# A change to a kernel

A Trainium2 kernel in raw Bass. Each change is traced through the code before it is run; then its result is given, and at the end why.

## The inputs

From the reference program:

~~~python
D_MODEL = 1024
BATCH = 1
SEQ = 256
DEPTH = 2
N_HEADS = 8
N_KV_HEADS = 2
HEAD_DIM = 64
Q_PER_KV = N_HEADS // N_KV_HEADS
ATTN_WIDTH = N_HEADS * HEAD_DIM
KV_WIDTH = N_KV_HEADS * HEAD_DIM
N_BRANCH = 3
CMP_LEN = 32
CMP_STRIDE = 16
CMP_HIDDEN = 128
SEL_LEN = 64
SEL_TOPK = 16
N_LOCAL_SEL = 2
WINDOW = 512
Q_BLOCK = 64
CONV_WIDTH = D_MODEL // 2
CONV_KERNEL = 31
MIX_WIDTH = ATTN_WIDTH + CONV_WIDTH
IN_WIDTH = ATTN_WIDTH + 6 * KV_WIDTH + N_HEADS * N_BRANCH + 2 * CONV_WIDTH
ROPE_THETA = 500000.0
ROPE_DIM = HEAD_DIM // 4
D_FF = 7 * D_MODEL // 2
N_EXPERTS = 8
TOP_K = 2
MOE_BLOCK = 128
EPS = 1e-6
GRID_W = 64
CTX_LEN = 256
N_MIXERS = 4
ROPE_THETA_2 = 10000.0
NEG_INF = -1e30
Q_BLOCK_2 = 128
D_FF_2 = -(-(8 * D_MODEL) // (3 * 256)) * 256
SWA_HEADS = D_MODEL // HEAD_DIM
SWA_KV_HEADS = 4
SWA_WINDOW = 128
NA_HEADS = D_MODEL // HEAD_DIM
NA_KH = 8
NA_KW = 16
NA_QCB = 16
NA_SLAB = 2 * NA_KW
POOL_WINDOWS = (2, 4, 8, 16)
POOL_GROUPS = len(POOL_WINDOWS)
def setup_inputs(seed=0):
    out = dict(first_inputs(seed))
    for name, value in second_inputs(seed + 1).items():
        if name != "x":
            out[name + "_2"] = value
    return out
def setup_inputs(seed=0):
    import zlib
    import numpy as np
    out = dict(_drawn_inputs(seed))
    spreads = {}
    factors = {'q_norm_g': 5.591,
     'k_norm_g': 4.055,
     'cmp_pos_k': 7.355,
     'conv_ln_b': 3.106,
     'b_ada_2': 6.117,
     'g_mix_2': 8.0,
     'g_ffn_2': 3.683,
     'swa_g_q_2': 8.0,
     'swa_g_k_2': 8.0,
     'swa_sink_2': 8.0,
     'na_g_q_2': 8.0,
     'na_g_k_2': 8.0,
     'na_rpb_2': 8.0}
    for name, (base, spread) in spreads.items():
        noise = np.random.default_rng([zlib.crc32(name.encode()), seed]).standard_normal(out[name].shape)
        drawn = base * np.exp(spread * noise) if base else spread * noise
        out[name] = jnp.asarray(drawn.astype(out[name].dtype))
    for name, factor in factors.items():
        out[name] = (out[name] * factor).astype(out[name].dtype)
    return out
~~~

## The kernel

This version passes the check below. Parts that the changes do not touch are left out, as marked.

~~~python
import math
from contextlib import ExitStack
import numpy as np
import concourse.bass as bass
from concourse import mybir
F32 = mybir.dt.float32
I32 = mybir.dt.int32
U32 = mybir.dt.uint32
ALU = mybir.AluOpType
ACT = mybir.ActivationFunctionType
AX = mybir.AxisListType
P = 128
S = 256
QT = S // P
D = 1024
KC = D // P
HD = 64
EPS = 1e-6
# ... lines 19 to 29 left out
COLW = 256
SLOTS = 6
FF1, FF2 = 3584, 2816
NE = 8
CAP = 96
HALVES = ((0, 512), (2048, 384))
MOE_SLOTS = 10
# ... lines 37 to 42 left out
IN_TILE = {"q0": (0, 256), "q1": (256, 256), "kv": (512, 256), "s0": (768, 256), "s1": (1024, 256), "g": (1280, 24),
           "u0": (1304, 256), "u1": (1560, 256), "u2": (1816, 256), "u3": (2072, 256)}
QKV = ("c4 c0 c1 nx c2 x4 x0 kc x1 kx x2 q0 x3 c3 c5 q1 x5".split(),
       "x0 x1 nc x2 q0 x3 x4 q1 c4 x5 c5 x6 kx0 c6 kc0 x7 c7 x8 kx1 c8 kc1 x9 c9 c10 c11 x10 x11".split())
# ... lines 47 to 52 stand in the diff
SKW = 127
NDR = 2 * GROWS - 1
MAGIC = 12582912.0
TWO_PI = (6.28125, 0.00193500518798828125, 3.01991598196e-7)
def constant_layout():
    at, out = 0, {}
# ... lines 59 to 63 left out
def shape_constants():
    layout, width = constant_layout()
    c = np.zeros((P, width), np.float32)
    def put(name, a):
        at, n = layout[name]
# ... lines 69 to 79 left out
    col = (np.arange(S) % GW)[None, :]
# ... lines 81 to 92 left out
def free(a, dims, off=0):
    return bass.AP(tensor=a.tensor, offset=a.offset + off, ap=[list(a.ap[0])] + dims)
# ... lines 95 to 98 left out
        self.qt, self.heads, self.q, self.k, self.nk, self.kt, self.v, self.mask = qt, heads, q, k, nk, kt, v, mask
        self.chunks = chunks
# ... lines 101 to 104 left out
        self.twice = nk <= S
# ... lines 106 to 114 left out
        return sorted(range(4), key=lambda j: (self.out_at(j)[1], self.out_at(j)[0]))
# ... lines 116 to 130 left out
def swa_batches(ctx):
    out = []
    for qt in range(QT):
        for a in (0, 2, 8, 10):
            heads = both_sides(a)
# ... lines 136 to 140 left out
def na_batches():
    out = []
    for qt in range(QT):
        for g in range(4):
            heads = [4 * g + j for j in range(4)]
# ... lines 146 to 149 left out
def scalar_banks():
# ... lines 151 to 170 left out
        for item in FRONT[l]:
            scalar() if item[0] in "qs" else vector({"kv": 2, "cols": 3, "ada": 0, "cv": 0, "hq": 2}.get(item, 1))
        attend(first_batches(), conv=True)
    vector(2 + 20)
# ... lines 175 to 180 stand in the diff
        if i == 0:
# ... lines 182 to 184 left out
def build(nc, a, out):
    ctx = ExitStack()
    with ctx:
        def sb(name, shape, dt=F32):
            return ctx.enter_context(nc.sbuf_tensor(name, shape, dt))
        def sem(name):
            return ctx.enter_context(nc.semaphore(name))
# ... lines 192 to 203 left out
        hT_ready = sem("hT_ready")
# ... lines 205 to 218 left out
        params = sem("params")
# ... lines 220 to 226 stand in the diff
        prob_ready = sem("prob_ready")
# ... lines 228 to 239 left out
        heads_filled = sem("heads_filled")
        heads_squared = sem("heads_squared")
        heads_turned = sem("heads_turned")
        heads_taken = sem("heads_taken")
        heads_ready = sem("heads_ready")
# ... lines 245 to 251 left out
        root_in = sem("root_in")
# ... lines 253 to 278 left out
        rows_loaded = sem("rows_loaded")
# ... lines 280 to 291 stand in the diff
        half_done = sem("half_done")
        src_summed = sem("src_summed")
# ... lines 294 to 299 stand in the diff
        down_part = sem("down_part")
# ... lines 301 to 303 left out
        tile_used = sem("tile_used")
# ... lines 305 to 307 left out
        vector_chain = sem("vector_chain")
# ... lines 309 to 311 left out
        bank_emptied = [sem(f"bank_emptied{i}") for i in range(2)]
# ... lines 313 to 316 left out
        tile_loaded = [sem(f"tile_loaded{i}") for i in range(MOE_SLOTS)]
# ... lines 318 to 322 left out
        xc = sb("xc", [P, QT * D])
        hT = sb("hT", [P, KC * S])
        big = sb("big", [P, QT * 3072])
        bigc = sb("bigc", [P, QT * 2048])
        work = sb("work", [P, QT * D])
        prob = sb("prob", [P, 2 * 4 * 512])
# ... lines 329 to 333 left out
        gateb = sb("gateb", [P, D])
        chunks = sb("chunks", [P, 4 * S])
# ... lines 336 to 349 left out
        gain2 = sb("gain2", [P, 4 * HD])
# ... lines 351 to 359 left out
        rpb = biasb[0:16, 0:NDR * SKW]
        small = sb("small", [P, 256])
# ... lines 362 to 374 left out
        skew = nc.dram_tensor("skew_scratch", [16, GW, NDR * SKW], F32, kind="Internal").ap()
        pacc = ctx.enter_context(nc.psum_tensor("pacc", [P, 2048], F32))
# ... lines 377 to 384 left out
        def cst(name, n=P):
            at, w = layout[name]
# ... lines 387 to 391 left out
        hTv = hT[:, :].rearrange("p (k t) -> p k t", k=KC)
        hTcv = hTc.rearrange("p (k t) -> p k t", k=KC)
# ... lines 394 to 400 left out
        product = gateb[:, :].rearrange("p (r n) -> p r n", r=2)
# ... lines 402 to 413 left out
        first_products = [big[:, 1024 + 128 * i:1152 + 128 * i] for i in range(2)]
        partial = bigc[:, 1024:1280]
        gate_part = [work[:, 512 * i:512 * i + 512] for i in range(2)]
        src_sums = probT[:, :].rearrange("p (s k t) -> p s k t", s=4, k=4)
# ... lines 418 to 423 stand in the diff
        def weight_sums(i, groups):
# ... lines 425 to 448 left out
        W = {n: a[n] for n in a}
# ... lines 450 to 483 left out
        ffn2 = [("ffn", w_gu[i], w_gu[i], FF2, w_dn[i], FF2 // COLW) for i in range(2)]
        stream += swa_o + [ffn2[0]] + swa_o + [ffn2[0]]
        stream += [("tile",) + col_tile(W["na_w_qkv_2"][0], 256 * j) for j in QKV_TILES[1]]
        stream += [("tile",) + row_tile(W["na_w_o_2"][0], t) for t in range(4)] + [ffn2[1]]
# ... lines 488 to 496 stand in the diff
        moe_tiles += [("d", 0, t, 0) for t in range(DOWN_TILES)]
        moe_at = {tile: m for m, tile in enumerate(moe_tiles)}
        moe_uses = [sum(m % MOE_SLOTS == i for m in range(len(moe_tiles))) for i in range(MOE_SLOTS)]
# ... lines 500 to 505 left out
        def moe_view(tile):
            at = moe_slot[moe_at[tile] % MOE_SLOTS]
# ... lines 508 to 515 left out
        def slot_view(n, kind):
            what, w = kind
            if what == "col":
                return slot(n).rearrange("p (k n) -> p k n", k=KC)[:, :, 0:w]
            return slot(n).rearrange("p (k n) -> p k n", n=w)
        def bcast(w, off, n, rep=1):
            return rows(w, off, [[0, P]] + ([[0, rep]] if rep > 1 else []) + [[1, n]])
        loads, row_loads = [], []
        at = 0
# ... lines 525 to 544 left out
        for j, name in enumerate(("swa_g_q_2", "swa_g_k_2", "na_g_q_2", "na_g_k_2")):
            loads.append((gain2[:, 64 * j:64 * j + 64], bcast(W[name], 0, 64)))
        loads.append((sink[:, :], bcast(W["swa_sink_2"], 0, 16)))
        loads.append((router[:, :].rearrange("p (k e) -> p k e", k=KC),
# ... lines 549 to 554 stand in the diff
            seen = {} if seen is None else seen
            def due(name, k=1):
                seen[name] = seen.get(name, 0) + k
                return seen[name]
# ... lines 559 to 587 left out
        def _(sp):
# ... lines 589 to 607 left out
            for item in stream:
# ... lines 609 to 620 left out
                else:
# ... lines 622 to 624 left out
                    with sp.Fori(0, NE) as e:
                        for m, tile in enumerate(moe_tiles):
# ... lines 627 to 633 left out
                            sp.wait_ge(slot_free[i], e * moe_uses[i] + (m // MOE_SLOTS + 1))
                            sp.dma_start(moe_view(tile), src).then_inc(tile_loaded[i], 16)
                    sp.wait_ge(slot_free[6], 1 + NE * moe_uses[6])
                    sp.dma_start(xcv, W["ctx_2"][0].rearrange("(t p) n -> p t n", p=P)).then_inc(xc_loaded, 16)
# ... lines 638 to 643 left out
        def _(pool):
            for dst, src in row_loads[1::2]:
                pool.dma_start(dst, src).then_inc(rows_pool, 16)
            for dst, src in loads[1::2]:
# ... lines 648 to 654 stand in the diff
                o = e * CAP
                pool.wait_ge(y_copied, e + 1)
# ... lines 657 to 665 left out
            for q in range(QT):
                for c in range(2):
                    j = 2 * q + c
                    pool.indirect_dma_start(big[:, j * D:j * D + D], None, expert_rows,
                                            bass.IndirectOffsetOnAxis(ap=top_i[:, j:j + 1], axis=0)).then_inc(rows_back[q], 16)
            pool.wait_ge(slot_free[7], 1 + NE * moe_uses[7])
# ... lines 672 to 690 stand in the diff
                    r = 2 * b.qt + rr
                    for j in range(4):
                        src = rows(skew, (b.heads[j] * GW) * pitch + (GROWS - 1 - r) * SKW + GW - 1,
                                   [[pitch - 1, GW], [SKW, GROWS], [1, GW]])
                        dst = biasb[64 * rr:64 * rr + 64, (i % 2) * 1024 + j * S:(i % 2) * 1024 + j * S + S]
# ... lines 696 to 699 left out
        def _(pe):
# ... lines 701 to 704 left out
            def tile(kind):
                n = pos["tile"]
                pos["tile"] += 1
                pe.wait_ge(tile_loaded[n % SLOTS], 16 * (n // SLOTS + 1 + moe_loads[n % SLOTS]))
# ... lines 709 to 756 left out
            def turned_half(src, q):
                if q:
                    turn_tokens(src, q)
                pe.wait_ge(hT_ready, due("hT_ready"))
            def token_tile(w, n, src, ready=None, into=None):
                t, filled, uses, emptied = bank()
                filled = into or filled
                pe.wait_ge(emptied, uses)
                for q in range(QT):
                    if ready is not None:
                        ready(q)
                    for k in range(KC):
                        ins = pe.matmul(t[:, q * 256:q * 256 + n], src[:, k, q * P:q * P + P], w[:, k, 0:n],
                                        start=(k == 0), stop=(k == KC - 1))
                        if k == 0:
# ... lines 772 to 777 stand in the diff
                owed[0] = 1
            def behind(ins):
                if owed[0]:
                    ins.then_inc(tile_used, owed[0])
                    owed[0] = 0
                return ins
            def attention(batches, layer1=False, mods=0, beside=None, conv=None, behind_sums=False, meanwhile=None,
# ... lines 785 to 792 left out
                def turn_into(s):
# ... lines 794 to 798 left out
                    elif b:
                        pe.wait_ge(bank_emptied[b - 1], (pos["t"] - (b - 1) + 1) // 2 + 1)
                    pos["turned", b] = pos.get(("turned", b), 0) + 1
                    return turn_bank[b]
                def scores(i):
                    b = batches[i]
                    if i > b.twice:
                        pe.wait_ge(scores_taken, taken0 + i - b.twice)
# ... lines 807 to 934 left out
            def ffn(src, groups, fresh):
                n0, t0, c0, d0, _ = ffn_plan[group0[0]]
# ... lines 937 to 944 left out
                def first_group():
                    tiles = [slot_view(n0 + j, ("col", COLW)) for j in range(2)]
                    for q in range(QT):
                        turned_half(fresh, q)
                        for cc in range(2):
                            lo = (q ^ cc) * P
                            for j in range(2):
# ... lines 952 to 956 left out
                                if cc == 1 and j == 0 and q == 1:
                                    ins.then_inc(tile_used, 1)
                            if q == 1:
                                ins.then_inc(gate_up_done[cc], 1)
                def gate_up(i):
# ... lines 962 to 964 left out
                    sums = weight_sums(i, groups)
# ... lines 966 to 968 left out
                    elif i > 3:
                        pe.wait_ge(products_taken, t0 + i - 3)
                    arrived(n)
                    def product(bank_, o, left, right):
                        for k in range(4):
                            ins = pe.matmul(bank_[:, o:o + P], left(k), right(k), start=(k == 0), stop=(k == 3))
                            if i == 1 and o == 0 and bank_ is a and k == 0:
                                ins.then_inc(tile_used, 1)
                        return ins
                    product(a, 0, lambda k: w[:, k, 0:P], lambda k: half(k, 0))
                    product(a, P, lambda k: w[:, 4 + k, 0:P], lambda k: half(4 + k, 0))
# ... lines 980 to 986 stand in the diff
                    product(b, 3 * P, lambda k: sums[:, 3, k, :], lambda k: half(4 + k, 1)).then_inc(tile_used, 1)
                def down(g):
# ... lines 989 to 992 left out
                    left = {1: h[:, 0:P], 2: h[:, 3 * P:4 * P], 3: hs[:, 3, :], 4: h[:, 2 * P:3 * P],
                            5: hs[:, 0, :], 6: hs[:, 1, :], 7: hs[:, 2, :]}
                    right = {1: w[:, 0, 0:512], 2: w[:, 1, 0:512], 3: w[:, 1, 512:1024], 4: ws[:, 3, :],
                             5: ws[:, 0, :], 6: ws[:, 1, :], 7: ws[:, 2, :]}
                    if g == 0:
                        pe.wait_ge(products_taken, t0 + last - 2)
# ... lines 999 to 1002 left out
                    for m in order:
                        if m == 6:
                            pe.wait_ge(down_summed, d0 + g + 1)
                        if g == 0 and m == 6:
                            pe.wait_ge(products_taken, t0 + last - 1)
                        if g == 0 and m == 5:
                            pe.wait_ge(products_taken, t0 + last)
# ... lines 1010 to 1013 left out
                    ins.then_inc(tile_used, 1)
# ... lines 1015 to 1022 left out
            X, Y, Z = [pacc[:, 512 * i:512 * i + 512] for i in range(3)]
# ... lines 1024 to 1114 left out
            def moe_dense():
# ... lines 1116 to 1132 left out
                def blocks(e, kind, half, nth):
# ... lines 1134 to 1176 left out
            pe.wait_ge(emptied, uses)
# ... lines 1178 to 1184 stand in the diff
                    transpose(t[:, 0:n], src[:, :], n).then_inc(filled, 1)
# ... lines 1186 to 1234 left out
            def behind_experts():
                for i in range(2):
                    tiles0, weights = pos["tile"], {}
                    pos["tile"] += len(QKV_TILES[i])
                    def project(item, ready=None):
                        stream_, m = item[0], int(item[1:])
                        if m not in weights:
# ... lines 1242 to 1249 stand in the diff
                    for item in QKV[i][:-LATE[i]]:
                        if item in ("nc", "nx"):
                            for q in range(QT):
                                turn_tokens(xcv if item == "nc" else xv, q)
# ... lines 1254 to 1260 stand in the diff
                        elif i == 0:
                            pe.wait_ge(heads_ready, {"kc": 1, "kx": 5, "q0": 7, "q1": 9}[item])
# ... lines 1263 to 1266 left out
                        else:
                            pe.wait_ge(heads_ready, 10 + {"q0": 2, "q1": 4, "kx0": 7, "kc0": 8, "kx1": 11, "kc1": 12}[item])
                            if item[0] == "q":
                                turn_heads(big, 3072, 0, 16, int(item[1]))
                            elif item[1] == "x":
                                turn_heads(big, 3072, 1024, 16, int(item[2]))
# ... lines 1273 to 1278 stand in the diff
                    if i == 0:
                        pe.wait_ge(heads_ready, 10)
                        turn_heads(bigc, 1536, 0, 16)
# ... lines 1282 to 1385 left out
                    w = tile(("col", n))
# ... lines 1387 to 1480 left out
        def _(act):
            due = counter()
            act.dma_start(xv, W["x"][0].rearrange("(t p) n -> p t n", p=P)).then_inc(x_loaded, 16)
            act.dma_start(const[:, 0:P + 2 * STRIPS], W["shape_constants"][:, 0:P + 2 * STRIPS]).then_inc(ident_loaded, 16)
            for dst, src in row_loads[0::2]:
                act.dma_start(dst, src).then_inc(rows_loaded, 16)
# ... lines 1487 to 1493 left out
            def root(v):
                act.wait_ge(root_in, due("root_in"))
                act.activation(v, v, ACT.Sqrt).then_inc(root_out, 1)
            mods = [0]
            def mod_rows(count):
                for _ in range(count):
                    n, part = divmod(mods[0], KC // 2)
                    mods[0] += 1
                    if part == KC // 2 - 1:
                        act.wait_ge(mod_filled, n + 1)
                        act.activation(modrow[:, :], mod_sums, ACT.Copy).then_inc(mod_row, 1)
            def passing_bank():
                return bank_order.pop(0)
            stats = [0]
            def head_squares():
                n = stats[0]
                stats[0] += 1
                act.wait_ge(heads_filled, n + 1)
# ... lines 1512 to 1517 stand in the diff
                def take_odd(i, t_):
# ... lines 1519 to 1542 left out
                def copy_shares(i):
                    act.wait_ge(output_done, due("output_done"))
                    if batches[i].gate is None:
                        act.activation(chunks[:, 0:S], po[:, S:2 * S], ACT.Copy).then_inc(shares_copied, 1)
# ... lines 1547 to 1699 left out
            for i in range(2):
# ... lines 1701 to 1708 stand in the diff
                ffn(FF2 // COLW)
# ... lines 1710 to 1715 left out
        def _(ve):
# ... lines 1717 to 1719 left out
            chain = [0]
            def link(ins):
                chain[0] += 1
                ins.then_inc(vector_chain, 1)
                ve.wait_ge(vector_chain, chain[0])
            def go(ins):
                chain[0] += 1
                ins.then_inc(vector_chain, 1)
            def settle():
                ve.wait_ge(vector_chain, chain[0])
# ... lines 1730 to 1742 left out
            def root():
                tell(root_in)
                ve.wait_ge(root_out, due("root_out"))
# ... lines 1746 to 1820 left out
            def attention(batches, beside=None, into=hTv, conv=None, around_shares=None, meanwhile=None):
# ... lines 1822 to 1901 left out
                def result(b):
                    ve.wait_ge(output_done, due("output_done"))
                    step = b.chunks[1] - b.chunks[0]
                    dst = into[:, b.chunks[0]:b.chunks[1] + 1:step, b.qt * P:b.qt * P + P]
# ... lines 1906 to 1927 left out
                for i, b in enumerate(batches):
# ... lines 1929 to 1938 left out
                    elif i < last:
                        shares(i + 1)
                    if conv is not None:
# ... lines 1942 to 1947 stand in the diff
                n0, t0, c0, d0, _ = ffn_plan[f]
                group0[0] += 1
                last = 2 * (groups - 1)
# ... lines 1951 to 1968 stand in the diff
                    arrived(n)
                    if i > 2:
                        ve.wait_ge(tile_used, n - 1)
                    sums = weight_sums(i, groups)
                    left_sums(*(sums[:, j, :, :] for j in range(4)), w[:, 0:4, 0:P], w[:, 4:8, 0:P],
                              w[:, 0:4, P:2 * P], w[:, 4:8, P:2 * P]).then_inc(weights_summed, 1)
                def sum_down(g):
# ... lines 1976 to 1978 left out
                    ve.wait_ge(tile_used, n0 + last + 1 + g if g < 2 else n - 1)
                    ws, hs, h = down_sums(g, groups), hidden_sums[g % 2], hidden[g]
                    go(right_sums(*(ws[:, j, :] for j in range(4)), w[:, 0, 0:512], w[:, 0, 512:1024],
                                  w[:, 1, 0:512], w[:, 1, 512:1024]))
                    settle()
# ... lines 1984 to 1993 stand in the diff
                    dst = gate_part[g % 2 ^ 1] if i % 2 else hidden[g]
                    ve.wait_ge(first_copied, t0 + i)
                    link(ve.tensor_tensor(pair(dst[:, 0:2 * P]), twice(first_products[i % 2]), pair(a[:, P:3 * P]), ALU.add))
# ... lines 1997 to 1999 left out
                    ve.sem_inc(products_taken, 1)
# ... lines 2001 to 2250 left out
            for b in range(2):
                ve.sem_inc(bank_emptied[b], 1)
# ... lines 2253 to 2278 left out
                tell(vector_setup)
# ... lines 2280 to 2288 stand in the diff
                    go(ve.tensor_scalar(an[:, 8 * s:8 * s + 8], cst("freq"), posf[:, s:s + 1], None, ALU.mult))
# ... lines 2290 to 2535 left out
            stats = [0]
            def take_heads(i, item):
                m, w = int(item[1:]), 1536 if i == 0 else 3072 if item[0] == "x" else 2048
                buf = big if item[0] == "x" else bigc
                at_ = m - 4 if i == 1 and item[0] == "c" else m
                o, step = (8 * (m // 2) + m % 2, 2) if i == 0 and m < 4 else (4 * at_, 1)
                heads = buf[:, 0:QT * w].rearrange("p (t h d) -> p t h d", t=QT, d=HD)[:, :, o:o + 3 * step + 1:step, :]
                if m >= FIRST_VALUE[i]:
                    t, filled, uses, emptied = bank()
                    ve.wait_ge(filled, uses)
                    go(ve.tensor_copy(heads, t[:, :].rearrange("p (t h d) -> p t h d", t=QT, d=HD)))
                    tell(emptied)
                    return None
                n = stats[0]
                stats[0] += 1
                b = pos["t"] % 2
                leave_bank()
                gain = (0 if m < 4 else 1) if i == 0 else 2 + m // 4
                r = small[:, 8 * n:8 * n + 8]
                ve.wait_ge(heads_squared, n + 1)
                go(ve.tensor_tensor(heads, pt[b][:, :].rearrange("p (t h d) -> p t h d", t=QT, d=HD),
                                    free(gain2[:, 64 * gain:64 * gain + 1], [[0, QT], [0, 4], [1, HD]]), ALU.mult))
                go(ve.tensor_reduce(r, work[:, (n % 2) * 512:(n % 2) * 512 + 512].rearrange("p (h d) -> p h d", d=HD),
                                    AX.X, ALU.add))
                tell(bank_emptied[b])
                def finish():
                    link(ve.tensor_scalar(r, r, 1.0 / HD, EPS, ALU.mult, ALU.add))
                    link(ve.reciprocal(r, r))
                    root()
                    link(ve.tensor_tensor(heads, heads, free(r[:, 0:1], [[4, QT], [1, 4], [0, HD]]), ALU.mult))
                    if i == 0 and item[0] == "x":
                        for q in range(QT):
                            x1, x2 = [free(buf[:, q * w + o * HD + 16 * e:q * w + o * HD + 16 * e + 1],
                                           [[HD * step, 4], [32, 2], [1, 16]]) for e in range(2)]
                            cos, sin = [free(cst(name)[:, 32 * q:32 * q + 1], [[0, 4], [16, 2], [1, 16]])
                                        for name in ("cos2", "sin2")]
# ... lines 2572 to 2577 stand in the diff
                        m = min(4, nheads // 2 - c4)
                        n = due("heads_turned")
# ... lines 2580 to 2612 left out
            for i in range(2):
                finish = []
                def finish_heads():
                    if finish and finish[0] is not None:
                        finish[0]()
                    finish.clear()
# ... lines 2619 to 2625 stand in the diff
                        heads_evac(4 if i == 0 else 16, kTv, S if item[1] == "c" else 0, int(item[2]) if i else None)
                    if item == ("q1", "kc1")[i]:
# ... lines 2628 to 2635 left out
                if i == 0:
                    take_next(QKV[0][0])
                    finish_heads()
                    add_rows()
# ... lines 2640 to 2645 stand in the diff
                        take_next(item)
                finish_heads()
                if i == 0:
# ... lines 2649 to 2651 left out
                    sums = wv[:, 0, :], big[:, 0:1024]
# ... lines 2653 to 2687 left out
~~~

## The check

Each version is built for the chip and then run in the instruction-level simulator with its race detector on. The run must end, and the outputs must be finite and agree with the reference within bounds. A version can fail by a data race, a semaphore race, a deadlock, NaN or inf, wrong values, a read of memory that it has not written, or a refusal by the build. The simulator fills memory that was never written with NaN and refuses most reads of bytes that still belong to an earlier tile.

## Change 1, to the kernel above

~~~diff
--- before.py
+++ after.py
@@ -47,6 +47,9 @@
 LATE = (1, 2)
 QKV_TILES = ((4, 0, 1, 2, 3, 5), tuple(range(12)))
 FIRST_VALUE = (5, 8)
+BLOCKWISE = QKV[1][QKV[1].index("nc") + 1:QKV[1].index("c11")]
+BLOCKWISE = [item for item in BLOCKWISE if item[0] in "xc"]
+SUMMED_TILES = sorted({int(item[1:]) for item in BLOCKWISE})
 CLEARED, CONDITION_IN, COLUMNS_IN, ANGLES_IN = 1, 2, 3, 4
 GW = 64
 GROWS = S // GW
@@ -175,6 +178,8 @@
     for i in range(2):
         for item in QKV[i]:
             if item[0] in "xc":
+                if i == 1 and item in BLOCKWISE:
+                    continue
                 scalar() if int(item[1:]) < FIRST_VALUE[i] else vector(1)
         attend(swa_batches(False) if i == 0 else na_batches())
         vector(2 + 2)
@@ -220,7 +225,6 @@
         params_pool = sem("params_pool")
         vector_setup = sem("vector_setup")
         conv_stage = sem("conv_stage")
-        positions = sem("positions")
         probT_ready = sem("probT_ready")
         even_filled = sem("even_filled")
         turn_free = [sem(f"turn_free{i}") for i in range(3)]
@@ -280,12 +284,11 @@
         rows_pool = sem("rows_pool")
         routed = sem("routed")
         root_out = sem("root_out")
-        rpb_loaded = sem("rpb_loaded")
+        rpb_moved = sem("rpb_moved")
         scores_done = sem("scores_done")
         scores_taken = sem("scores_taken")
         shifted = sem("shifted")
         sines = sem("sines")
-        skewed = sem("skewed")
         squares = sem("squares")
         stored = sem("stored")
         sum_done = sem("sum_done")
@@ -294,6 +297,9 @@
         weights_summed = sem("weights_summed")
         first_copied = sem("first_copied")
         products_taken = sem("products_taken")
+        products_made = sem("products_made")
+        first_made = sem("first_made")
+        tokens_summed = sem("tokens_summed")
         gate_silued = sem("gate_silued")
         ffn_hidden = sem("ffn_hidden")
         down_summed = sem("down_summed")
@@ -418,6 +424,12 @@
         sum_buffer = [prob[:, 2048 * i:2048 * i + 2048] for i in range(2)]
         hidden_sums = [chunks[:, 512 * i:512 * i + 512].rearrange("p (s t) -> p s t", s=4) for i in range(2)]
         product_banks = [(pt[0], pt[1]), (pacc[:, 0:512], pacc[:, 512:1024]), (pacc[:, 1024:1536], pacc[:, 1536:2048])]
+        block_sums = ([gateb[:, 0:512], gateb[:, 512:1024], chunks[:, 0:512], chunks[:, 512:1024]],
+                      [xc[:, 512 * j:512 * j + 512] for j in range(4)])
+        block_sums = [[v.rearrange("p (k n) -> p k n", k=4) for v in b] for b in block_sums]
+        ctx_sums = prob[:, 2048:4096].rearrange("p (s k t) -> p s k t", s=4, k=4)
+        first_blocks = [work[:, 1280 + 128 * j:1408 + 128 * j] for j in range(2)]
+        block_part = work[:, 1024:1280]
         down_bank = {1: pt[0], 2: pt[1], 6: pacc[:, 0:512], 3: pacc[:, 512:1024], 4: po,
                      5: pacc[:, 1024:1536], 7: pacc[:, 1536:2048]}
         DOWN_PARTS = 6
@@ -488,9 +500,14 @@
         ffn_plan, n = [], 0
         for item in stream:
             if item[0] == "ffn":
-                ffn_plan.append((n, sum(2 * (p[-1] - 1) for p in ffn_plan), sum(p[-1] - 1 for p in ffn_plan),
+                blocks = len(BLOCKWISE) if len(ffn_plan) == 3 else 0
+                ffn_plan.append((n, sum(2 * (p[-1] - 1) for p in ffn_plan) + blocks, sum(p[-1] - 1 for p in ffn_plan),
                                  sum(p[-1] for p in ffn_plan), item[-1]))
             n += {"tile": 1, "ffn": 3 * item[-1] if item[0] == "ffn" else 0, "moe": 0}[item[0]]
+        blocks_at = ffn_plan[2][0] + 3 * ffn_plan[2][-1]
+        blocks_taken = ffn_plan[3][1] - len(BLOCKWISE)
+        def sums_before(f):
+            return 4 * len(SUMMED_TILES) - len(BLOCKWISE) if f == 3 else 0
         moe_tiles = []
         for half in range(2):
             moe_tiles += [(kind, half, kc, 0) for kind in "gu" for kc in range(KC)]
@@ -549,6 +566,10 @@
                       W["moe_router"][0].rearrange("(k p) e -> p k e", p=P)))
         pos_loads = [(posi[:, t:t + 1], rows(W["positions"], t * P, [[1, P], [1, 1]])) for t in range(QT)]
         pos_loads.append((posi[0:NCMP, 2:3], rows(W["positions"], 31, [[16, NCMP], [1, 1]])))
+        def block_heads(item):
+            m = int(item[1:])
+            buf, at = (big, m * COLW) if item[0] == "x" else (bigc, (m - 4) * COLW)
+            return buf[:, :].rearrange("p (t n) -> p t n", t=QT)[:, :, at:at + COLW]
         bank_order = scalar_banks()
         block = ctx.enter_context(nc.Block())
         def counter(seen=None):
@@ -648,7 +669,7 @@
                 pool.dma_start(dst, src).then_inc(params_pool, 16)
             pool.wait_ge(vector_setup, CLEARED)
             for dst, src in pos_loads:
-                pool.dma_start(dst, src, allow_slow_non_contiguous=True).then_inc(positions, 16)
+                pool.dma_start(dst, src, allow_slow_non_contiguous=True).then_inc(params_pool, 16)
             pool.sem_inc(slot_free[7], 1)
             pool.sem_inc(y_free, 1)
             for e in range(NE):
@@ -672,19 +693,38 @@
             pool.memset(rpb[:, :], 0.0).then_inc(rpb_laid, 1)
             pool.wait_ge(rpb_laid, 1)
             rv = rpb[:, :].rearrange("h (r n) -> h r n", r=NDR)
-            pool.dma_start(rv[:, :, 48:79], W["na_rpb_2"][0, :, 4:4 + NDR, :]).then_inc(rpb_loaded, 16)
-            pool.wait_ge(rpb_loaded, 16)
+            pool.dma_start(rv[:, :, 48:79], W["na_rpb_2"][0, :, 4:4 + NDR, :]).then_inc(rpb_moved, 16)
+            pool.wait_ge(rpb_moved, 16)
             pool.tensor_scalar(rpb[:, :], rpb[:, :], HD ** 0.5, None, ALU.mult).then_inc(rpb_laid, 1)
             pool.wait_ge(rpb_laid, 2)
             pool.wait_ge(heads_ready, 10)
-            pool.dma_start(skew, free(rpb[:, :], [[0, GW], [1, NDR * SKW]])).then_inc(skewed, 16)
-            pool.wait_ge(skewed, 16)
+            pool.dma_start(skew, free(rpb[:, :], [[0, GW], [1, NDR * SKW]])).then_inc(rpb_moved, 16)
+            pool.wait_ge(rpb_moved, 32)
             pitch = NDR * SKW
             def mask_bias(i):
                 pool.wait_ge(bias_loaded[i % 2], 128 * (i // 2 + 1))
                 bb = biasb[:, (i % 2) * 1024:(i % 2) * 1024 + 1024].rearrange("p (j k) -> p j k", j=4)
                 pool.tensor_tensor(bb, bb, free(cst("na"), [[0, 4], [1, S]]), ALU.add).then_inc(bias_masked[i % 2], 1)
+            def sum_blocks(s, m):
+                n = blocks_at + m
+                w = slot_view(n, ("col", COLW))
+                t1, t2, t3, t4 = block_sums[s % 2]
+                b11, b12, b21, b22 = w[:, 0:4, 0:P], w[:, 0:4, P:2 * P], w[:, 4:8, 0:P], w[:, 4:8, P:2 * P]
+                done = blocks_taken + 4 * s
+                pool.wait_ge(tile_loaded[n % SLOTS], 16 * (n // SLOTS + 1 + NE * moe_uses[n % SLOTS]))
+                pool.wait_ge(tile_used, n - 1 if s > 1 else blocks_at)
+                if s == 1:
+                    pool.wait_ge(tokens_summed, 2)
+                pool.tensor_tensor(t1, b12, b11, ALU.subtract).then_inc(weights_summed, 1)
+                pool.tensor_tensor(t3, b22, b12, ALU.subtract).then_inc(weights_summed, 1)
+                pool.wait_ge(weights_summed, done + 1)
+                pool.tensor_tensor(t2, b22, t1, ALU.subtract).then_inc(weights_summed, 1)
+                pool.wait_ge(weights_summed, done + 3)
+                pool.tensor_tensor(t4, b21, t2, ALU.subtract).then_inc(weights_summed, 1)
             for i, b in enumerate(na_batches()):
+                if i == 2:
+                    for s, m in enumerate(SUMMED_TILES):
+                        sum_blocks(s, m)
                 if i >= 2:
                     pool.wait_ge(bias_used, i - 1)
                 for rr in range(2):
@@ -772,6 +812,34 @@
                             behind(ins)
                 ins.then_inc(filled, 1)
                 return ins
+            def block_tile(u, item, w):
+                x_side = item[0] == "x"
+                src, sums = (hTv, src_sums) if x_side else (hTcv, ctx_sums)
+                s = SUMMED_TILES.index(int(item[1:]))
+                a, b = product_banks[u % 3]
+                if u == 0:
+                    for k in range(2):
+                        pe.wait_ge(bank_emptied[k], (pos["t"] - k + 1) // 2 + 1)
+                elif u == 1:
+                    pe.wait_ge(hT_ready, due("hT_ready", 2))
+                elif u > 2:
+                    pe.wait_ge(products_taken, blocks_taken + u - 2)
+                def product(bank_, o, left, right):
+                    for k in range(4):
+                        ins = pe.matmul(bank_[:, o:o + P], left(k), right(k), start=(k == 0), stop=(k == 3))
+                        if o == 0 and bank_ is a and k == 0:
+                            behind(ins)
+                    return ins
+                t1, t2, t3, t4 = block_sums[s % 2]
+                product(a, 0, lambda k: src[:, k, 0:P], lambda k: w[:, k, 0:P]).then_inc(first_made, 1)
+                product(a, P, lambda k: src[:, 4 + k, 0:P], lambda k: w[:, 4 + k, 0:P])
+                pe.wait_ge(tokens_summed, 1 if x_side else 3)
+                product(b, 3 * P, lambda k: sums[:, 3, k, :], lambda k: w[:, 4 + k, P:2 * P])
+                pe.wait_ge(weights_summed, blocks_taken + 4 * s + 4)
+                product(b, 2 * P, lambda k: sums[:, 2, k, :], lambda k: t3[:, k, :])
+                product(b, P, lambda k: sums[:, 0, k, :], lambda k: t1[:, k, :])
+                product(a, 2 * P, lambda k: sums[:, 1, k, :], lambda k: t2[:, k, :])
+                product(b, 0, lambda k: src[:, 4 + k, P:2 * P], lambda k: t4[:, k, :]).then_inc(products_made, 1)
             owed = [0]
             def mark_used():
                 assert not owed[0]
@@ -980,7 +1048,7 @@
                     if i == 1:
                         pe.wait_ge(src_summed, f + 1)
                     product(b, 2 * P, lambda k: w[:, 4 + k, P:2 * P], lambda k: src_sums[:, 3, k, :])
-                    pe.wait_ge(weights_summed, t0 + i)
+                    pe.wait_ge(weights_summed, t0 + sums_before(f) + i)
                     product(a, 2 * P, lambda k: sums[:, 1, k, :], lambda k: src_sums[:, 1, k, :])
                     product(b, P, lambda k: sums[:, 0, k, :], lambda k: src_sums[:, 0, k, :])
                     product(b, 0, lambda k: sums[:, 2, k, :], lambda k: src_sums[:, 2, k, :])
@@ -1178,7 +1246,7 @@
             transpose(t[:, 0:104], rowsA[:, :], 104).then_inc(filled, 1)
             def turn_columns():
                 pe.wait_ge(params, 16 * (1 + len(loads[0::2])))
-                pe.wait_ge(params_pool, 16 * len(loads[1::2]))
+                pe.wait_ge(params_pool, 16 * (len(loads[1::2]) + len(pos_loads)))
                 for src, n in ((rowsB, 96), (rowsC, 64)):
                     t, filled, uses, emptied = bank()
                     pe.wait_ge(emptied, uses)
@@ -1242,8 +1310,13 @@
                             n = tiles0 + QKV_TILES[i].index(m)
                             pe.wait_ge(tile_loaded[n % SLOTS], 16 * (n // SLOTS + 1 + moe_loads[n % SLOTS]))
                             weights[m] = slot_view(n, ("col", COLW))
-                        token_tile(weights[m], COLW, hTv if stream_ == "x" else hTcv, ready,
-                                   heads_filled if m < FIRST_VALUE[i] else None)
+                        if i == 1 and item in BLOCKWISE:
+                            block_tile(BLOCKWISE.index(item), item, weights[m])
+                        else:
+                            if item == "c11":
+                                pe.wait_ge(products_taken, blocks_taken + len(BLOCKWISE) - 2)
+                            token_tile(weights[m], COLW, hTv if stream_ == "x" else hTcv, ready,
+                                       heads_filled if m < FIRST_VALUE[i] else None)
                         if item == [other for other in QKV[i] if other in (f"x{m}", f"c{m}")][-1]:
                             mark_used()
                     first_of = {item[0]: item for item in reversed(QKV[i]) if item[0] in "xc"}
@@ -1254,7 +1327,7 @@
                         elif item[0] in "xc":
                             if i == 0 and item == first_of["c"]:
                                 project(item, lambda q: pe.wait_ge(ctx_taken, q + 1))
-                            elif item == first_of["xc"[i]]:
+                            elif i == 0 and item == first_of["x"]:
                                 project(item, lambda q: pe.wait_ge(hT_ready, due("hT_ready")))
                             else:
                                 project(item)
@@ -1273,6 +1346,8 @@
                             else:
                                 turn_heads(bigc, 2048, 0, 16, int(item[2]))
                     pe.wait_ge(qT_ready, due("qT_ready"))
+                    if i:
+                        pe.wait_ge(products_taken, blocks_taken + len(BLOCKWISE))
                     attention(swa_batches(False) if i == 0 else na_batches(), layer1=(i == 1), out_of=hTv,
                               beside=lambda: project(QKV[i][-LATE[i]]),
                               meanwhile=lambda part: project(QKV[i][-1]) if part == 0 and LATE[i] == 2 else None)
@@ -1512,6 +1587,18 @@
                 o = (n % 2) * 512
                 act.activation(work[:, o:o + 512], pt[passing_bank()][:, :], ACT.Square).then_inc(heads_squared, 1)
                 root(small[:, 8 * n:8 * n + 8])
+            def copy_first(u):
+                act.wait_ge(first_made, u + 1)
+                if u > 1:
+                    act.wait_ge(products_taken, blocks_taken + u - 1)
+                act.activation(first_blocks[u % 2], product_banks[u % 3][0][:, 0:P], ACT.Copy).then_inc(first_copied, 1)
+            def block_squares(u, item):
+                n = stats[0]
+                stats[0] += 1
+                act.wait_ge(products_taken, blocks_taken + u + 1)
+                act.activation(work[:, (n % 2) * 512:(n % 2) * 512 + 512].rearrange("p (t n) -> p t n", t=QT),
+                               block_heads(item), ACT.Square).then_inc(heads_squared, 1)
+                root(small[:, 8 * n:8 * n + 8])
             def exps(batches, mods_beside=0, conv=None):
                 last = len(batches) - 1
                 order = turn_order(passing_bank()) if batches[0].gate is None else None
@@ -1701,8 +1788,16 @@
                 if i == 0:
                     head_squares()
                 norm_stats(xcv if i else xv)
+                raw = []
                 for item in QKV[i][1 - i:-1]:
-                    if item[0] in "xc" and int(item[1:]) < FIRST_VALUE[i]:
+                    if i and item in BLOCKWISE:
+                        u = BLOCKWISE.index(item)
+                        copy_first(u)
+                        if raw:
+                            block_squares(*raw.pop())
+                        if int(item[1:]) < FIRST_VALUE[i]:
+                            raw.append((u, item))
+                    elif item[0] in "xc" and int(item[1:]) < FIRST_VALUE[i]:
                         head_squares()
                 exps(swa_batches(False) if i == 0 else na_batches())
                 norm_stats(xv)
@@ -1942,6 +2037,22 @@
                         conv(i)
                 result(batches[last])
                 ve.sem_inc(mixed_attn, 1)
+            def left_sums(s1, s2, s3, s4, a11, a12, a21, a22):
+                go(ve.tensor_tensor(s1, a21, a22, ALU.add))
+                go(ve.tensor_tensor(s3, a11, a21, ALU.subtract))
+                ve.wait_ge(vector_chain, chain[0] - 1)
+                link(ve.tensor_tensor(s2, s1, a11, ALU.subtract))
+                return ve.tensor_tensor(s4, a12, s2, ALU.subtract)
+            def right_sums(s1, s2, s3, s4, b11, b12, b21, b22):
+                go(ve.tensor_tensor(s1, b12, b11, ALU.subtract))
+                go(ve.tensor_tensor(s3, b22, b12, ALU.subtract))
+                ve.wait_ge(vector_chain, chain[0] - 1)
+                link(ve.tensor_tensor(s2, b22, s1, ALU.subtract))
+                return ve.tensor_tensor(s4, b21, s2, ALU.subtract)
+            def twice(a):
+                return free(a[:, 0:1], [[0, 2], [1, P]])
+            def pair(a):
+                return a.rearrange("p (m t) -> p m t", m=2)
             group0 = [0]
             def ffn(src, groups):
                 f = group0[0]
@@ -1951,18 +2062,6 @@
                 def arrived(n):
                     moe = NE * moe_uses[n % SLOTS] if f else 0
                     ve.wait_ge(tile_loaded[n % SLOTS], 16 * (n // SLOTS + 1 + moe))
-                def left_sums(s1, s2, s3, s4, a11, a12, a21, a22):
-                    go(ve.tensor_tensor(s1, a21, a22, ALU.add))
-                    go(ve.tensor_tensor(s3, a11, a21, ALU.subtract))
-                    ve.wait_ge(vector_chain, chain[0] - 1)
-                    link(ve.tensor_tensor(s2, s1, a11, ALU.subtract))
-                    return ve.tensor_tensor(s4, a12, s2, ALU.subtract)
-                def right_sums(s1, s2, s3, s4, b11, b12, b21, b22):
-                    go(ve.tensor_tensor(s1, b12, b11, ALU.subtract))
-                    go(ve.tensor_tensor(s3, b22, b12, ALU.subtract))
-                    ve.wait_ge(vector_chain, chain[0] - 1)
-                    link(ve.tensor_tensor(s2, b22, s1, ALU.subtract))
-                    return ve.tensor_tensor(s4, b21, s2, ALU.subtract)
                 def sum_weights(i):
                     n = n0 + 1 + i
                     w = slot_view(n, ("col", COLW))
@@ -1984,10 +2083,6 @@
                     link(left_sums(*(hs[:, j, :] for j in range(4)), h[:, 0:P], h[:, 3 * P:4 * P],
                                    h[:, P:2 * P], h[:, 2 * P:3 * P]))
                     ve.sem_inc(down_summed, 1)
-                def twice(a):
-                    return free(a[:, 0:1], [[0, 2], [1, P]])
-                def pair(a):
-                    return a.rearrange("p (m t) -> p m t", m=2)
                 def combine(i):
                     g = (i + 1) // 2
                     a, b = product_banks[i % 3]
@@ -2280,9 +2375,8 @@
             ve.wait_ge(ident_loaded, 16)
             an, kk = ang[:, 0:24], ang[:, 72:96]
             def make_angles():
-                ve.wait_ge(positions, 16 * len(pos_loads))
                 ve.wait_ge(params, 16 * (1 + len(loads[0::2])))
-                ve.wait_ge(params_pool, 16 * len(loads[1::2]))
+                ve.wait_ge(params_pool, 16 * (len(loads[1::2]) + len(pos_loads)))
                 link(ve.tensor_scalar(nsink[:, :], sink[:, :], -1.0, None, ALU.mult))
                 link(ve.tensor_copy(posf[:, :], posi[:, :]))
                 for s in range(3):
@@ -2572,6 +2666,42 @@
                             rotate(x1, x2, cos, sin, (4, 2, 16))
                     ve.sem_inc(heads_ready, 1)
                 return finish
+            def sum_tokens(src, sums):
+                link(left_sums(*(sums[:, j, :, :] for j in range(4)), src[:, 0:4, 0:P], src[:, 4:8, 0:P],
+                               src[:, 0:4, P:2 * P], src[:, 4:8, P:2 * P]))
+                ve.sem_inc(tokens_summed, 1)
+            def take_blocks(item):
+                u, m = BLOCKWISE.index(item), int(item[1:])
+                a, b = product_banks[u % 3]
+                heads = block_heads(item)
+                top, bottom = heads[:, 0, :], heads[:, 1, :]
+                ve.wait_ge(products_made, u + 1)
+                ve.wait_ge(first_copied, blocks_taken + u + 1)
+                link(ve.tensor_tensor(pair(top), twice(first_blocks[u % 2]), pair(a[:, P:3 * P]), ALU.add))
+                link(ve.tensor_tensor(pair(block_part), twice(top[:, P:2 * P]), pair(b[:, P:3 * P]), ALU.add))
+                go(ve.tensor_tensor(pair(bottom), twice(block_part[:, P:2 * P]), pair(b[:, 0:2 * P]), ALU.add))
+                link(ve.tensor_tensor(top[:, P:2 * P], block_part[:, 0:P], b[:, 3 * P:4 * P], ALU.add))
+                ve.sem_inc(products_taken, 1)
+                if m >= FIRST_VALUE[1]:
+                    return None
+                n = stats[0]
+                stats[0] += 1
+                def finish():
+                    r = small[:, 8 * n:8 * n + 8]
+                    gain = 2 + m // 4
+                    ve.wait_ge(heads_squared, n + 1)
+                    link(ve.tensor_reduce(r, work[:, (n % 2) * 512:(n % 2) * 512 + 512].rearrange("p (h d) -> p h d", d=HD),
+                                          AX.X, ALU.add))
+                    link(ve.tensor_scalar(r, r, 1.0 / HD, EPS, ALU.mult, ALU.add))
+                    link(ve.reciprocal(r, r))
+                    ve.sem_inc(root_in, 1)
+                    every = heads.rearrange("p t (h d) -> p t h d", d=HD)
+                    link(ve.tensor_tensor(every, every, free(gain2[:, 64 * gain:64 * gain + 1], [[0, QT], [0, 4], [1, HD]]),
+                                          ALU.mult))
+                    ve.wait_ge(root_out, due("root_out"))
+                    link(ve.tensor_tensor(every, every, free(r[:, 0:1], [[4, QT], [1, 4], [0, HD]]), ALU.mult))
+                    ve.sem_inc(heads_ready, 1)
+                return finish
             def heads_evac(nheads, dst, off=0, part=None):
                 for q in range(QT):
                     for c4 in range(0, nheads // 2, 4) if part is None else (4 * part,):
@@ -2619,7 +2749,9 @@
                 def take_next(item):
                     if item[0] in "xc":
                         finish_heads()
-                        finish.append(take_heads(i, item))
+                        finish.append(take_blocks(item) if i and item in BLOCKWISE else take_heads(i, item))
+                        if i and item == "x0":
+                            sum_tokens(hTv, src_sums)
                     elif item[0] == "q":
                         heads_evac(16, qTv, part=int(item[1]))
                     else:
@@ -2640,6 +2772,8 @@
                     modulated(0, 0, 0, "g_mix_2", hTv, already, between=lead)
                 else:
                     modulated(1, 0, 1, "g_mix_2", hTcv, context_ended, between=lead)
+                    ve.sem_inc(tokens_summed, 1)
+                    sum_tokens(hTcv, ctx_sums)
                 behind = QKV[0][2:-LATE[0]] if i == 0 else QKV[1][QKV[1].index("nc") + 1:-LATE[1]]
                 for item in behind:
                     if item != "nx":
~~~

### Trace

1. Hunks in order.
 - BLOCKWISE and SUMMED_TILES are new; scalar_banks skips BLOCKWISE items.
 - positions folds into params_pool; rpb_loaded and skewed fold into rpb_moved.
 - products_made, first_made and tokens_summed are new.
 - New views: block_sums (gateb, chunks, xc), ctx_sums (prob), first_blocks and block_part (work).
 - ffn_plan offsets, blocks_at, blocks_taken, sums_before and block_heads are added.
 - Pool: merged waits, and sum_blocks before batch 2.
 - PE: block_tile, the f=3 weights_summed wait, turn_columns wait, c11 wait, hT_ready moved, and a wait before attention.
 - ACT: copy_first, block_squares.
 - VE: helpers hoisted, sum_tokens, take_blocks, two tokens_summed increments after modulated.

2. The lists. The slice after "nc" and before "c11", filtered to x and c, gives x2 x3 x4 c4 x5 c5 x6 c6 x7 c7 x8 c8 x9 c9 c10. That is 15 items. SUMMED_TILES is 2..10, nine tiles. x0, x1, c11, x10 and x11 stay with token_tile, and scalar_banks drops exactly the others.

3. Merged semaphores. Both params_pool waits ask for `len(loads[1::2]) + len(pos_loads)`, the full total, so no partial count is read. The position loads need only vector_setup 1, the first count. rpb_moved is waited at 16 before the second DMA is issued, then at 32. Both merges count correctly.

4. weights_summed. Before the blocks it stands at blocks_taken. Pool adds 4 × 9 = 36. For f=3, t0 = blocks_taken + 15 and sums_before = 36 - 15 = 21, so the wait is blocks_taken + 36 + i, as needed. Inside sum_blocks, t2 waits done+1 (t1) and t4 waits done+3 (t1, t3, t2). Each Q7 core takes instructions in FIFO order, so completion counts follow issue, and the waits give completion between these dependent Pool instructions. PE waits for done+4. The counts hold.

5. Weight buffers. For s=2 (tile 4), Pool waits `n - 1` = blocks_at+3, so tiles 0..3 are used, tile 2 (s=0) among them. For s=8 it waits blocks_at+9, covering tile 8 (s=6). mark_used follows the last use, and `behind(ins)` fires on a later matmul or transpose, so earlier matmuls are complete. Tile 10 is released only at x10 and tile 11 at x11, in order. No cycle arises here, because c10 asks only for tiles 0..8.

6. First contents. sum_tokens(hTv) runs at x0 and raises tokens_summed to 1. The increment after modulated gives 2, and sum_tokens(hTcv) gives 3. PE waits for 1 on x and 3 on c. Pool waits for 2 before writing xc, so the context is consumed by then. chunks was read by the earlier FFN's matmuls, covered by tile_used ≥ blocks_at. gateb is less clear: tile_used says that the last down matmul has finished. The lines that read gateb are left out, so that place stays open.

7. Product banks. u=0 uses pt[0], pt[1] after both bank_emptied waits. u=1 uses pacc's first two banks after hT_ready by 2, u=2 the last two, and u=3 returns to pt with products_taken ≥ blocks_taken+1. For u=14 the wait is blocks_taken+12, which frees u=11. c11 waits for +13, so u=12 (12 mod 3 = 0, the pt pair) is taken before token_tile writes there. Attention waits for +15. Reuse between items is ordered.

8. Inside one item. PE runs `product(a, 0, ...).then_inc(first_made, 1)` and then directly `product(a, P, ...)`, with `product(a, 2 * P, ...)` later. ACT runs `act.wait_ge(first_made, u + 1)` and reads `product_banks[u % 3][0][:, 0:P]`. Does anything keep PE off bank a during that read? For u=0, a is pt[0]: ACT may read columns 0..127 while PE writes 128..255 and later 256..383, on the same 128 partitions. Between the two products there is no wait. PE waits on tokens_summed before b's first product and on weights_summed before t3; neither counts ACT's copy. first_copied is waited only by VE in take_blocks.

9. A middle item, u=4 (x5). a is pacc[:, 0:512]. The products_taken ≥ blocks_taken+2 wait frees u=1's banks. first_made 5 fires after four matmuls of 128 columns. ACT also has products_taken ≥ blocks_taken+3, which guards first_blocks[0] only. The next four matmuls write the same bank unguarded. u=14 has the same shape.

10. Disjoint columns do not save it. The Trainium skill's page on PSUM says that TensorE writing and ScalarE reading one bank × quadrant at once raises PSUM_COLLISION even at disjoint columns, and that guarding must be by bank. The FFN's printed gate_up shows the contrast: neither product(a, 0) nor product(a, P) carries a completion increment in its printed lines, and the last product into b increments tile_used. VE's own reads of a and b follow products_made, raised on the last product, and also first_copied, so they are safe. Starting a new group in a clears bits only after the first group is complete, so the values themselves are not at risk from accumulation.

11. take_blocks arithmetic and legality. Each tensor_tensor before products_taken has one PSUM operand and one SBUF operand, within the VectorE rule. top[0:P] = first + a[P:2P], top[P:2P] = first + a[2P:3P]. That half feeds block_part with b[P:3P]; bottom adds b[0:2P] to the second half of block_part. The last op overwrites top's second half after its reader is linked. The `go` for bottom is followed by a linked op, whose wait covers both before products_taken. block_squares writes alternate work halves; the reduce of item n precedes that of n+1 on VE, and root(small) orders ACT against it.

12. Forecast. Counts, buffer reuse and values trace through. The fault met first is the unordered pair on bank a: ACT's copy_first read beside PE's next product, first at x2. gateb, whose readers are unseen, is a second possible race. A detector that looks only at overlapping bytes would let the first one go, which leaves some chance of passing. The likely result is a data race of the PSUM bank kind.

Verdict before the run: it fails with a data race (chance of passing: 35 in 100).

### Result

The version failed with a data race.

~~~text
PsumBankConflict: PSUM bank conflict (core 0): Activation READ(pt0) and the earlier PE WRITE(pt0) both use PSUM bank 4, partitions 0-31, and nothing orders them: the earlier instruction is PE instruction #9160 and engine Activation is only synchronized with PE instructions through #9156.
Prior Instruction I-11759 :  PE Matmult out=[dt.float32@pt0_set+128:[[512, 128], [1, 128]]] in=[dt.float32@ring_set+1792:[[12288, 128], [1, 128]], dt.float32@hT_set+1792:[[2048, 128], [1, 128]]] start_tensor_calc=False stop_tensor_calc=True tile_size=(128, 128) tile_position=(0, 0) 
Current Instruction I-20409 : ACT Activation wait:S[first_made]>=1 out=[dt.float32@work_set+1280:[[2048, 128], [1, 128]]] in=[dt.float32@pt0_set:[[512, 128], [1, 128]], 0, 1, 0] func=ActivationFunctionType.Copy  update:S[first_copied]++1
~~~

## Trying a fix

Step 8 found this fault. PE #9156 ends `product(a, 0, ...)` and raises `first_made`; #9160 ends `product(a, P, ...)` at pt0+128, unordered with the ACT read. Later `product(a, 2 * P, ...)` is exposed alike, so `first_made` must follow bank a's last write.

~~~diff
--- before.py
+++ after.py
@@ -832,5 +832,5 @@
                     return ins
                 t1, t2, t3, t4 = block_sums[s % 2]
-                product(a, 0, lambda k: src[:, k, 0:P], lambda k: w[:, k, 0:P]).then_inc(first_made, 1)
+                product(a, 0, lambda k: src[:, k, 0:P], lambda k: w[:, k, 0:P])
                 product(a, P, lambda k: src[:, 4 + k, 0:P], lambda k: w[:, 4 + k, 0:P])
                 pe.wait_ge(tokens_summed, 1 if x_side else 3)
@@ -839,5 +839,5 @@
                 product(b, 2 * P, lambda k: sums[:, 2, k, :], lambda k: t3[:, k, :])
                 product(b, P, lambda k: sums[:, 0, k, :], lambda k: t1[:, k, :])
-                product(a, 2 * P, lambda k: sums[:, 1, k, :], lambda k: t2[:, k, :])
+                product(a, 2 * P, lambda k: sums[:, 1, k, :], lambda k: t2[:, k, :]).then_inc(first_made, 1)
                 product(b, 0, lambda k: src[:, 4 + k, P:2 * P], lambda k: t4[:, k, :]).then_inc(products_made, 1)
             owed = [0]
~~~

After the moved increment PE writes only bank b in that item, and bank a returns three items later behind `products_taken`. The count stays one per item. ACT's copy now also depends on `weights_summed` and `tokens_summed`, but PE needs the squares of an item only after projecting the next one, so no cycle appears. A race that the first one hid, such as Pool's early write to gateb, remains the main risk. Chance of passing: 77 in 100.

The patched version passed the check.

The run confirms that raising `first_made` after bank a's last write in the item removes the conflict, and that none of the new waits deadlocks. It showed no race on gateb; that risk was a guess at left-out lines. The patched version was not run on a chip. It cures the fault but gives up the overlap of ACT's copy with the three products into b that precede `product(a, 2 * P, ...)`. A PE wait on `first_copied` before `product(a, P, ...)` would also order them.

## Why change 1 failed

What decides is the bank, not the columns: the message names bank and partitions 0-31, and the Trainium skill's PSUM page asks for guarding by bank × 32-partition quadrant. Before the change these items went through `token_tile`, whose `ins.then_inc(filled, 1)` sits on the last matmul, so `head_squares` read only a finished bank. A chip would be harmed if the accesses overlap: the page measures `PSUM_COLLISION` with wrong data read.

The trace in hindsight. The forecast was right; step 8, with step 10's bank rule, decided it. False words:
- Step 5, "so tiles 0..3 are used": blocks_at+3 covers tiles 0..2. Tile 2 is included, so the closing holds.
- Step 8, "first_copied is waited only by VE in take_blocks": VE's `combine` also has `ve.wait_ge(first_copied, t0 + i)`.
- Step 10, "neither product(a, 0) nor product(a, P) carries a completion increment": at i == 1 the first matmul of `product(a, 0)` increments `tile_used`.

Step 6's gateb doubt and its order of `sum_tokens` rest on left-out lines. The patched version leaves that access unchanged and the simulator reports no race there. Step 12's doubt about a detector that checks only overlapping bytes is settled: this one checks banks.

To carry over. When a change signals another engine after the first of several matmul groups that share one PSUM bank, check that every PE write to that bank in the 32-partition quadrants that the reader touches precedes the signal or waits for the reader. Disjoint columns do not separate them; different quadrants do.
